# A change to a kernel

A Trainium2 kernel in Tile. Each change is traced through the code before it is run; then its result is given, and at the end why.

## The inputs

From the reference program:

~~~python
D_MODEL = 1024
BATCH = 1
SEQ = 1024
DEPTH = 1
CHUNK = 64
GLA_HEADS = 4
GLA_DK = D_MODEL // 2 // GLA_HEADS
GLA_DV = D_MODEL // GLA_HEADS
GLA_QK = GLA_HEADS * GLA_DK
GLA_V = GLA_HEADS * GLA_DV
GLA_GATE_RANK = 16
GLA_TAU = 16.0
SGU_GROUPS = 4
SGU_BLOCK = 128
SGU_WIDTH = D_MODEL
SGU_DG = SGU_WIDTH // SGU_GROUPS
D_FF = -(-8 * D_MODEL // (3 * 256)) * 256
EPS = 1e-6
IN_SPLITS = (GLA_QK, GLA_QK, GLA_V, GLA_V, GLA_GATE_RANK,
             SGU_WIDTH, SGU_WIDTH, D_MODEL, D_MODEL)
D_IN = int(sum(IN_SPLITS))
IN_OFFSETS = tuple(int(o) for o in np.cumsum(IN_SPLITS)[:-1])
kernel_name = "hybrid_gla_sgu_swiglu_sandwich"
_drawn_inputs = setup_inputs
def setup_inputs(seed: int = 0) -> dict:
    key = jax.random.key(seed)
    ks = jax.random.split(key, 20)
    L = DEPTH
    nrm = jax.random.normal
    def gain(k, shape):
        return 1.0 + 0.05 * nrm(k, shape, jnp.float32)
    return {
        "x": nrm(ks[0], (BATCH, SEQ, D_MODEL), jnp.float32),
        "norm_pre_mix": gain(ks[1], (L, D_MODEL)),
        "w_in": nrm(ks[2], (L, D_MODEL, D_IN), jnp.float32) * D_MODEL ** -0.5,
        "w_gate_up": nrm(ks[3], (L, GLA_GATE_RANK, GLA_QK), jnp.float32) * GLA_GATE_RANK ** -0.5,
        "b_gate": 0.01 * nrm(ks[4], (L, GLA_QK), jnp.float32),
        "gla_norm": gain(ks[5], (L, GLA_HEADS, GLA_DV)),
        "sgu_ln_g": gain(ks[6], (L, SGU_GROUPS, SGU_DG)),
        "sgu_ln_b": 0.02 * nrm(ks[7], (L, SGU_GROUPS, SGU_DG), jnp.float32),
        "w_spatial": nrm(ks[8], (L, SGU_GROUPS, SGU_BLOCK, SGU_BLOCK), jnp.float32) * SGU_BLOCK ** -0.5,
        "b_spatial": 1.0 + 0.02 * nrm(ks[9], (L, SGU_GROUPS, SGU_BLOCK), jnp.float32),
        "w_branch_gla": nrm(ks[10], (L, GLA_V, D_MODEL), jnp.float32) * GLA_V ** -0.5,
        "w_branch_sgu": nrm(ks[11], (L, SGU_WIDTH, D_MODEL), jnp.float32) * SGU_WIDTH ** -0.5,
        "w_out": nrm(ks[12], (L, D_MODEL, D_MODEL), jnp.float32) * D_MODEL ** -0.5,
        "norm_post_mix": gain(ks[13], (L, D_MODEL)),
        "norm_pre_ffn": gain(ks[14], (L, D_MODEL)),
        "w_ffn_in": nrm(ks[15], (L, D_MODEL, 2 * D_FF), jnp.float32) * D_MODEL ** -0.5,
        "w_ffn_out": nrm(ks[16], (L, D_FF, D_MODEL), jnp.float32) * D_FF ** -0.5,
        "norm_post_ffn": gain(ks[17], (L, D_MODEL)),
    }
def setup_inputs(seed=0):
    import zlib
    import numpy as np
    out = dict(_drawn_inputs(seed))
    spreads = {}
    factors = {}
    for name, (base, spread) in spreads.items():
        noise = np.random.default_rng([zlib.crc32(name.encode()), seed]).standard_normal(out[name].shape)
        drawn = base * np.exp(spread * noise) if base else spread * noise
        out[name] = __import__('jax').numpy.asarray(drawn.astype(out[name].dtype))
    for name, factor in factors.items():
        out[name] = (out[name] * factor).astype(out[name].dtype)
    return out
~~~

## The kernel

This version passes the check below.

~~~python
from contextlib import ExitStack
import concourse.bass as bass
import concourse.tile as tile
from concourse import mybir
from concourse.masks import make_identity
from concourse._compat import with_exitstack
F32 = mybir.dt.float32
F32R = mybir.dt.float32r
AF = mybir.ActivationFunctionType
ALU = mybir.AluOpType
PSUM = bass.MemoryType.PSUM
DRAM = bass.MemoryType.DRAM
P = 128
D = 1024
S = 1024
KT = D // P
NT = S // P
HEADS = 4
DK = 128
DV = 256
DFF = 2816
NF = DFF // P
EPS = 1e-6
OQ, OK, OV, OR, OA, OU, OSV, OG1, OG2 = 0, 512, 1024, 2048, 3072, 3088, 4112, 5136, 6160
@with_exitstack
def hybrid_block(ctx, tc, I, out):
    nc = tc.nc
    x = I["x"][0]
    w_in = I["w_in"][0]
    cst = ctx.enter_context(tc.tile_pool(name="cst", bufs=1))
    pa = ctx.enter_context(tc.tile_pool(name="pa", bufs=14))
    pw = ctx.enter_context(tc.tile_pool(name="pw", bufs=4))
    pr = ctx.enter_context(tc.tile_pool(name="pr", bufs=4))
    pl = ctx.enter_context(tc.tile_pool(name="pl", bufs=2))
    px = ctx.enter_context(tc.tile_pool(name="px", bufs=11))
    py = ctx.enter_context(tc.tile_pool(name="py", bufs=2))
    pst = ctx.enter_context(tc.tile_pool(name="pst", bufs=3))
    pm = ctx.enter_context(tc.tile_pool(name="pm", bufs=8))
    ps = ctx.enter_context(tc.tile_pool(name="ps", bufs=4, space=PSUM))
    pt = ctx.enter_context(tc.tile_pool(name="pt", bufs=4, space=PSUM))
    pd = ctx.enter_context(tc.tile_pool(name="pd", bufs=1, space=DRAM))
    def dram(name, shape):
        return pd.tile(shape, F32, tag=name, name=name)
    kd_d = dram("kd_d", [HEADS, P, S])
    u_d = dram("u_d", [KT, P, S])
    o_d = dram("o_d", [KT, P, S])
    g1_d = dram("g1_d", [KT, P, S])
    g2_d = dram("g2_d", [KT, P, S])
    yg_d = dram("yg_d", [KT, P, S])
    ys_d = dram("ys_d", [KT, P, S])
    m_d = dram("m_d", [KT, P, S])
    x1_d = dram("x1_d", [NT, P, D])
    f_d = dram("f_d", [2, NF, P, 512])
    def big(dt, name):
        return pa.tile([P, 4, 512], dt, tag="A", name=name)
    def slot(name, shape=(P, 1024), dt=F32):
        return px.tile(list(shape), dt, tag="X", name=name)
    def load(name, src, shape=(P, 1024)):
        t = pl.tile(list(shape), F32, tag="L", name=name)
        nc.sync.dma_start(out=t, in_=src)
        return t
    def bank(name):
        return ps.tile([P, 512], F32, tag="mm", name=name)
    def tbank(name):
        return pt.tile([P, 512], F32, tag="tp", name=name)
    def small(name, shape):
        return pm.tile(shape, F32, tag="m", name=name)
    def split(hi, lo, src):
        nc.scalar.activation(hi, src, AF.Copy)
        nc.vector.tensor_tensor(out=lo, in0=src, in1=hi, op=ALU.subtract)
    def by4(t):
        return t.rearrange("p (a b) -> p a b", a=4)
    def gain(name):
        return load(f"gain_{name}", I[name][0][None, :].broadcast_to([P, 1024]))
    mhalf = cst.tile([P, 8], F32, name="mhalf")
    nc.gpsimd.memset(mhalf, -0.5)
    ident = cst.tile([P, P], F32, name="ident")
    make_identity(nc, ident)
    def power(rs):
        nc.gpsimd.tensor_tensor(out=rs, in0=rs, in1=mhalf[:, : rs.shape[-1]], op=ALU.pow)
    def rsqrt_mean(ss, n, name):
        rs = small(f"rs_{name}", [P, ss.shape[-1]])
        nc.vector.tensor_scalar(out=rs, in0=ss, scalar1=1.0 / n, scalar2=EPS, op0=ALU.mult, op1=ALU.add)
        power(rs)
        return rs
    def prod3(acc, lh, ll, rh, rl, first, last, onto=False):
        nc.tensor.matmul(acc, lhsT=lh, rhs=rh, start=first, stop=False, skip_group_check=onto)
        nc.tensor.matmul(acc, lhsT=lh, rhs=rl, start=False, stop=False, skip_group_check=onto)
        nc.tensor.matmul(acc, lhsT=ll, rhs=rh, start=False, stop=last, skip_group_check=onto)
    class Background:
        def __init__(self):
            self.tasks = []
        def add(self, gen):
            self.tasks.append(gen)
            return gen
        def step(self, n):
            while n > 0 and self.tasks:
                try:
                    next(self.tasks[0])
                    n -= 1
                except StopIteration:
                    self.tasks.pop(0)
        def need(self, gen):
            while any(t is gen for t in self.tasks):
                self.step(1)
        def drain(self):
            while self.tasks:
                self.step(1)
    bg = Background()
    class Operands:
        def __init__(self, name):
            self.name = name
            self.raw = {}
            self.hl = {}
        def quad(self, r, c):
            if (r, c) not in self.raw:
                self.raw[r, c] = big(F32, f"{self.name}raw{r}{c}")
            return self.raw[r, c]
        def put(self, m, src, cols):
            if m not in self.hl:
                self.hl[m] = (big(F32R, f"{self.name}h{m}"), big(F32R, f"{self.name}l{m}"))
            hi, lo = self.hl[m]
            split(hi[:, :, cols], lo[:, :, cols], src)
        def tile(self, row, tt):
            r = tt // 4
            cols = slice((tt % 4) * P, (tt % 4) * P + P)
            for c in range(2):
                b = tbank(f"tp_{self.name}{tt}{c}")
                for j in range(4):
                    nc.tensor.transpose(b[:, j * P : (j + 1) * P], row[:, (c * 4 + j) * P : (c * 4 + j + 1) * P], ident)
                nc.scalar.activation(self.quad(r, c)[:, :, cols], by4(b), AF.Copy)
        def sum(self, m, x, y, op, cols, eng):
            t = py.tile([P, 4, P], F32, tag="Y", name=f"{self.name}s{m}")
            eng.tensor_tensor(out=t, in0=x[:, :, cols], in1=y[:, :, cols], op=op)
            self.put(m, t, cols)
        def second(self, tt):
            cols = slice((tt % 4) * P, (tt % 4) * P + P)
            self.put(4, self.raw[1, 1][:, :, cols], cols)
            self.sum(2, self.raw[1, 0], self.raw[1, 1], ALU.add, cols, nc.vector)
        def first(self, tt):
            cols = slice((tt % 4) * P, (tt % 4) * P + P)
            self.put(3, self.raw[0, 0][:, :, cols], cols)
        def sum5(self, tt):
            cols = slice((tt % 4) * P, (tt % 4) * P + P)
            self.sum(5, self.raw[0, 0], self.raw[0, 1], ALU.add, cols, nc.vector)
        def sum1(self, tt):
            cols = slice((tt % 4) * P, (tt % 4) * P + P)
            self.sum(1, self.raw[0, 0], self.raw[1, 1], ALU.add, cols, nc.gpsimd)
        def rest(self):
            a11, a12, a21, a22 = self.raw[0, 0], self.raw[0, 1], self.raw[1, 0], self.raw[1, 1]
            s7 = [slot(f"{self.name}s7{i}", (P, 2, 512)) for i in range(2)]
            self.last = nc.gpsimd.tensor_tensor(out=a21, in0=a21, in1=a11, op=ALU.subtract)
            for i in range(2):
                two = slice(2 * i, 2 * i + 2)
                nc.vector.tensor_tensor(out=s7[i], in0=a12[:, two], in1=a22[:, two], op=ALU.subtract)
            hi, lo = big(F32R, f"{self.name}h6"), big(F32R, f"{self.name}l6")
            self.hl[6] = (hi, lo)
            for i in range(2):
                two = slice(2 * i, 2 * i + 2)
                split(hi[:, two], lo[:, two], a21[:, two])
            hi, lo = big(F32R, f"{self.name}h7"), big(F32R, f"{self.name}l7")
            self.hl[7] = (hi, lo)
            for i in range(2):
                two = slice(2 * i, 2 * i + 2)
                split(hi[:, two], lo[:, two], s7[i])
            self.raw = {}
    ORDER = (4, 2, 3, 5, 1, 6, 7)
    class Pair:
        def __init__(self, name, W, c0, c1, done):
            self.name, self.W, self.c0, self.c1, self.done = name, W, c0, c1, done
            self.w = {}
            self.raw = None
            self.park = {}
            self.out = [None, None]
        def fetch(self):
            self.raw = []
            for k in range(2):
                t = pr.tile([P, 4, 256], F32, tag="raw", name=f"raw_{self.name}{k}")
                rows = self.W[k * 512 : (k + 1) * 512, :].rearrange("(k p) c -> p k c", p=P)
                if self.c1 == self.c0 + P:
                    nc.sync.dma_start(out=t, in_=rows[:, :, self.c0 : self.c0 + 256])
                else:
                    nc.sync.dma_start(out=t[:, :, 0:P], in_=rows[:, :, self.c0 : self.c0 + P])
                    nc.sync.dma_start(out=t[:, :, P:256], in_=rows[:, :, self.c1 : self.c1 + P])
                self.raw.append(t)
        def prepare(self, m):
            a, b = self.raw
            w11, w12, w21, w22 = a[:, :, 0:P], a[:, :, P:256], b[:, :, 0:P], b[:, :, P:256]
            ops = {2: (w11,), 5: (w22,), 4: (w21, w11, ALU.subtract), 3: (w12, w22, ALU.subtract),
                   1: (w11, w22, ALU.add), 6: (w11, w12, ALU.add), 7: (w21, w22, ALU.add)}[m]
            src = ops[0]
            if len(ops) == 3:
                src = py.tile([P, 4, P], F32, tag="Y", name=f"wsum_{self.name}{m}")
                nc.vector.tensor_tensor(out=src, in0=ops[0], in1=ops[1], op=ops[2])
            w = pw.tile([P, 2, 4, P], F32R, tag="w", name=f"w_{self.name}{m}")
            split(w[:, 0], w[:, 1], src)
            self.w[m] = w
        def product(self, m, A):
            hi, lo = A.hl[m]
            w = self.w.pop(m)
            base = {6: 3, 7: 1}.get(m)
            acc = self.park[base, "bank"] if base else bank(f"{self.name}_m{m}")
            for k in range(4):
                prod3(acc, w[:, 0, k], w[:, 1, k], hi[:, k], lo[:, k], base is None and k == 0, k == 3, base is not None)
            self.collect(m, acc)
        def collect(self, m, acc):
            pk = self.park
            T1, T2 = slice(0, 512), slice(512, 1024)
            def emit(col, half, in0, in1):
                if self.out[col] is None:
                    self.out[col] = slot(f"{self.name}_o{col}")
                o = self.out[col][:, T2 if half else T1]
                nc.vector.tensor_tensor(out=o, in0=in0, in1=in1, op=ALU.add)
                self.done(self, col, half, o)
            if m == 4:
                pk["a"] = slot(f"{self.name}_pa", (P, 2, 512))
                nc.scalar.activation(pk["a"][:, 0], acc, AF.Copy)
            elif m == 2:
                nc.scalar.activation(pk["a"][:, 1], acc, AF.Copy)
                emit(0, 1, acc, pk["a"][:, 0])
            elif m == 3:
                pk[3, "bank"] = acc
            elif m == 5:
                pk["b"] = slot(f"{self.name}_pb", (P, 2, 512))
                nc.scalar.activation(pk["b"][:, 0], acc, AF.Copy)
                emit(1, 0, pk[3, "bank"], pk["b"][:, 0])
                nc.vector.tensor_tensor(out=pk["a"][:, 0], in0=pk["a"][:, 0], in1=pk["b"][:, 0], op=ALU.subtract)
            elif m == 1:
                pk[1, "bank"] = acc
                nc.scalar.activation(pk["b"][:, 1], acc, AF.Copy)
                nc.vector.tensor_tensor(out=pk["b"][:, 1], in0=pk["b"][:, 1], in1=pk["a"][:, 1], op=ALU.subtract)
            elif m == 6:
                emit(1, 1, acc, pk["b"][:, 1])
            elif m == 7:
                emit(0, 0, acc, pk["a"][:, 0])
                self.park = None
    LEAD = 2
    class Stream:
        def __init__(self, pairs, A, twin):
            self.A = A
            self.todo = []
            self.hold = 11 if twin else 0
            if twin:
                a, b = pairs[:2]
                for g in ((4, 2), (3,), (5,)):
                    self.todo += [(p, m) for p in (a, b) for m in g]
                self.todo += [(p, m) for m in (1, 6, 7) for p in (a, b)]
                pairs = pairs[2:]
            for p in pairs:
                self.todo += [(p, m) for m in ORDER]
            self.order = []
            for p, _ in self.todo:
                if p not in self.order:
                    self.order.append(p)
            self.at = 0
            self.ready = 0
            self.fetched = 0
        def fetch(self, n):
            while self.fetched < min(n, len(self.order)):
                self.order[self.fetched].fetch()
                self.fetched += 1
        def prepare(self, n):
            while self.ready < min(n, len(self.todo)):
                p, m = self.todo[self.ready]
                self.fetch(self.order.index(p) + 1)
                p.prepare(m)
                self.ready += 1
        def run(self, n=None, fill=0):
            end = len(self.todo) if n is None else min(len(self.todo), self.at + n)
            while self.at < end:
                p, m = self.todo[self.at]
                self.prepare(self.at + 1 + LEAD)
                if self.at >= self.hold:
                    self.fetch(self.order.index(p) + 2)
                p.product(m, self.A)
                self.at += 1
                bg.step(fill)
    ones = cst.tile([P, 1], F32, name="ones")
    nc.vector.memset(ones, 1.0)
    zero = cst.tile([P, 1], F32, name="zero")
    nc.vector.memset(zero, 0.0)
    later = cst.tile([P, P], F32, name="later")
    nc.gpsimd.memset(later, 0.0)
    nc.gpsimd.memset(later[0:64, 0:64], 1.0 / 16)
    nc.gpsimd.memset(later[64:128, 64:128], 1.0 / 16)
    nc.gpsimd.affine_select(out=later, in_=later, pattern=[[-1, P]], compare_op=ALU.is_gt, fill=0.0, base=0,
                            channel_multiplier=1)
    laterr = cst.tile([P, P], F32R, name="laterr")
    nc.vector.tensor_copy(laterr, later)
    chunks = cst.tile([P, 2], F32, name="chunks")
    nc.vector.memset(chunks, 0.0)
    nc.vector.memset(chunks[0:64, 0:1], 1.0 / 16)
    nc.vector.memset(chunks[64:128, 1:2], 1.0 / 16)
    chunksr = cst.tile([P, 2], F32R, name="chunksr")
    nc.vector.tensor_copy(chunksr, chunks)
    decay = cst.tile([P, HEADS, NT * 2], F32, name="decay")
    vecs = cst.tile([P, 24], F32, name="vecs")
    ln_g, ln_b, gn = vecs[:, 0:8], vecs[:, 8:16], vecs[:, 16:24]
    A = Operands("a")
    def norm_tile(tt):
        xt = xts[tt]
        a = slot(f"a_{tt}")
        ss = small(f"ss_{tt}", [P, 1])
        nc.scalar.activation(a, xt, AF.Square, accum_out=ss)
        rs = rsqrt_mean(ss, D, f"a{tt}")
        nc.vector.scalar_tensor_tensor(out=a, in0=xt, scalar=rs, in1=g_pre, op0=ALU.mult, op1=ALU.mult)
        A.tile(a, tt)
    def store(dst, t):
        nc.gpsimd.dma_start(out=dst, in_=t)
    def to_dram(func, dst, base):
        def done(p, col, half, o):
            nc.scalar.activation(o, o, func)
            if (col, half) in ((0, 0), (1, 1)):
                store(dst[base + col], p.out[col])
        return done
    heads = [dict() for _ in range(HEADS)]
    groups = [dict() for _ in range(4)]
    def kq_done(h):
        def done(p, col, half, o):
            if col == 1:
                nc.scalar.activation(o, o, AF.Copy, scale=DK ** -0.5)
            if (col, half) == (0, 0):
                heads[h]["k"], heads[h]["q"] = p.out
                heads[h]["kt"] = bg.add(k_rows(h))
        return done
    def v_done(h):
        def done(p, col, half, o):
            if (col, half) == (0, 0):
                heads[h]["vT"] = p.out
                heads[h]["scan"] = bg.add(scan(h))
        return done
    def r_done(h):
        def done(p, col, half, o):
            nc.scalar.activation(o, o, AF.Silu)
            if (col, half) in ((0, 0), (1, 1)):
                bg.need(heads[h]["scan"])
                t = load(f"ot_{h}{col}", o_d[h * 2 + col])
                nc.vector.tensor_tensor(out=t, in0=t, in1=p.out[col], op=ALU.mult)
                store(yg_d[h * 2 + col], t)
        return done
    def sv_done(g):
        def done(p, col, half, o):
            nc.scalar.activation(o, o, AF.Gelu_apprx_tanh)
            if (col, half) == (0, 0):
                groups[g]["vT"] = p.out
                bg.add(spatial(g))
        return done
    def low_rank():
        with tc.issue_after(A.last.ins):
            wa = slot("wa", (P, KT, 16))
            nc.gpsimd.dma_start(out=wa, in_=w_in[:, OA : OA + 16].rearrange("(k p) c -> p k c", p=P))
            wah = slot("wah", (P, KT, 64), F32R)
            nc.gpsimd.tensor_copy(wah, zero.broadcast_to([P, KT * 64]).rearrange("p (k c) -> p k c", k=KT))
            al = slot("al", (96, S))
            nc.gpsimd.memset(al[64:96, :], 1.0)
            wg = slot("wg", (96, 512))
            nc.gpsimd.memset(wg, 0.0)
            nc.gpsimd.dma_start(out=wg[0:16, :], in_=I["w_gate_up"][0])
            nc.gpsimd.dma_start(out=wg[32:48, :], in_=I["w_gate_up"][0])
            nc.gpsimd.dma_start(out=wg[64:65, :], in_=I["b_gate"][0:1, :])
            vr = slot("vr", (24, P))
            nc.gpsimd.dma_start(out=vr[0:8], in_=I["sgu_ln_g"][0].rearrange("g (c p) -> (g c) p", p=P))
            nc.gpsimd.dma_start(out=vr[8:16], in_=I["sgu_ln_b"][0].rearrange("g (c p) -> (g c) p", p=P))
            nc.gpsimd.dma_start(out=vr[16:24], in_=I["gla_norm"][0].rearrange("g (c p) -> (g c) p", p=P))
        split(wah[:, :, 0:16], wah[:, :, 32:48], wa)
        b = tbank("vecT")
        nc.tensor.transpose(b[:, 0:24], vr, ident[0:24, 0:24])
        nc.vector.tensor_copy(vecs, b[:, 0:24])
        for half in range(2):
            acc = bank(f"al_{half}")
            terms = ((3, 0), (7, 1), (4, 1)) if half == 0 else ((6, 0), (3, 0), (4, 1))
            n = 0
            for m, c in terms:
                hi, lo = A.hl[m]
                for k in range(4):
                    for part in (hi, lo):
                        nc.tensor.matmul(acc[0:64], lhsT=wah[:, c * 4 + k, :], rhs=part[:, k], start=n == 0,
                                         stop=n == 23)
                        n += 1
            nc.scalar.activation(al[0:64, half * 512 : half * 512 + 512], acc[0:64], AF.Copy)
        return al, wg
    def decays(al, wg):
        lh = slot("lh", (P, 1024), F32R)
        ll = slot("ll", (P, 1024), F32R)
        e = slot("e")
        for h in range(HEADS):
            lgs = []
            for q in range(2):
                lg = tbank(f"lg_{h}{q}")
                lgs.append(lg)
                for j in range(4):
                    tt = q * 4 + j
                    nc.tensor.matmul(lg[:, j * P : (j + 1) * P], lhsT=al[:, tt * P : (tt + 1) * P],
                                     rhs=wg[:, h * P : (h + 1) * P], start=True, stop=True)
                nc.scalar.activation(e[:, q * 512 : q * 512 + 512], lg, AF.Abs)
            yield
            yield
            nc.scalar.activation(e, e, AF.Exp, scale=-1.0)
            nc.scalar.activation(e, e, AF.Ln, bias=ones)
            for q in range(2):
                cols = slice(q * 512, q * 512 + 512)
                nc.vector.scalar_tensor_tensor(out=e[:, cols], in0=lgs[q], scalar=0.0, in1=e[:, cols], op0=ALU.min,
                                               op1=ALU.subtract)
            split(lh, ll, e)
            for _ in range(6):
                yield
            tot = tbank(f"tot_{h}")
            for tt in range(NT):
                for part, first in ((lh, True), (ll, False)):
                    nc.tensor.matmul(tot[:, 2 * tt : 2 * tt + 2], lhsT=part[:, tt * P : (tt + 1) * P], rhs=chunksr,
                                     start=first, stop=not first)
            nc.scalar.activation(decay[:, h], tot[:, 0 : NT * 2], AF.Exp)
            yield
            yield
            kd = slot(f"kd_{h}")
            for q in range(2):
                cols = slice(q * 512, q * 512 + 512)
                gg = tbank(f"gg_{h}{q}")
                nc.tensor.matmul(gg, lhsT=laterr, rhs=lh[:, cols], start=True, stop=False)
                nc.tensor.matmul(gg, lhsT=laterr, rhs=ll[:, cols], start=False, stop=True)
                nc.scalar.activation(kd[:, cols], gg, AF.Exp)
            store(kd_d[h], kd)
            yield
    def k_rows(h):
        bg.need(heads[0]["decays"])
        kd = load(f"kdl_{h}", kd_d[h])
        kk = slot(f"kk_{h}")
        for q in range(2):
            b = tbank(f"kt_{h}{q}")
            for j in range(4):
                tt = q * 4 + j
                nc.tensor.transpose(b[:, j * P : (j + 1) * P], heads[h]["k"][:, tt * P : (tt + 1) * P], ident)
            cols = slice(q * 512, q * 512 + 512)
            nc.vector.tensor_tensor(out=kk[:, cols], in0=b, in1=kd[:, cols], op=ALU.mult)
            yield
        heads[h]["kk"] = kk
    def scan(h):
        hd = heads[h]
        v = [None, None]
        state = None
        o = None
        def rows(half):
            v[half] = slot(f"v_{h}{half}", (P, 4, DV))
            for q in range(2):
                b = tbank(f"vt_{h}{half}{q}")
                for j in range(2):
                    tt = half * 4 + q * 2 + j
                    for c in range(2):
                        nc.tensor.transpose(b[:, (j * 2 + c) * P : (j * 2 + c + 1) * P],
                                            hd["vT"][c][:, tt * P : (tt + 1) * P], ident)
                nc.scalar.activation(v[half][:, q * 2 : q * 2 + 2, :], b.rearrange("p (a b) -> p a b", a=2), AF.Copy)
                yield
        def update(tt):
            ubs = [tbank(f"u_{h}{tt}{c}") for c in range(2)]
            for j in range(2):
                for c in range(2):
                    part = slice(c * 64, c * 64 + 64)
                    nc.tensor.matmul(ubs[c][:, j * DV : (j + 1) * DV],
                                     lhsT=hd["kk"][part, (tt + j) * P : (tt + j + 1) * P],
                                     rhs=v[(tt + j) // 4][part, (tt + j) % 4, :], start=True, stop=True)
            return ubs
        for half in range(2):
            yield from rows(half)
        on = None
        for tt in range(NT):
            if tt % 2 == 0:
                ubs = update(tt)
                yield
            sts = []
            for c in range(2):
                st = pst.tile([P, DV], F32, tag="st", name=f"st_{h}{tt}{c}")
                u = ubs[c][:, (tt % 2) * DV : (tt % 2) * DV + DV]
                if state is None:
                    nc.vector.tensor_copy(st, u)
                else:
                    i = tt * 2 + c
                    nc.vector.scalar_tensor_tensor(out=st, in0=state, scalar=decay[:, h, i : i + 1], in1=u,
                                                   op0=ALU.mult, op1=ALU.add)
                state = st
                sts.append(st)
            yield
            if tt % 2 == 0:
                o = tbank(f"o_{h}{tt}")
            oc = slice((tt % 2) * DV, (tt % 2) * DV + DV)
            for c in range(2):
                t0 = tt * P + c * 64
                nc.tensor.matmul(o[c * 64 : c * 64 + 64, oc], lhsT=hd["q"][:, t0 : t0 + 64], rhs=sts[c], start=True,
                                 stop=True)
            yield
            if tt % 4 == 0:
                on = slot(f"on_{h}{tt}", (P, 4, DV))
            if tt % 2 == 1:
                ss = small(f"sso_{h}{tt}", [P, 2])
                for j in range(2):
                    nc.scalar.activation(on[:, tt % 4 - 1 + j, :], o[:, j * DV : (j + 1) * DV], AF.Square,
                                         accum_out=ss[:, j : j + 1])
                rs = rsqrt_mean(ss, DV, f"o{h}{tt}")
                for j in range(2):
                    nc.vector.tensor_scalar(out=on[:, tt % 4 - 1 + j, :], in0=o[:, j * DV : (j + 1) * DV],
                                            scalar1=rs[:, j : j + 1], scalar2=None, op0=ALU.mult)
                yield
                yield
            if tt % 4 == 3:
                half = tt // 4
                oT = slot(f"oT_{h}{half}", (P, 2, 512))
                for c in range(2):
                    b = tbank(f"ot_{h}{half}{c}")
                    for j in range(4):
                        nc.tensor.transpose(b[:, j * P : (j + 1) * P], on[:, j, c * P : (c + 1) * P], ident)
                    nc.scalar.activation(oT[:, c], b, AF.Copy, scale=gn[:, h * 2 + c : h * 2 + c + 1])
                    yield
                store(o_d[h * 2 : h * 2 + 2, :, half * 512 : half * 512 + 512].rearrange("k p t -> p k t"), oT)
    def mixer_constants():
        wsp = slot("wsp", (P, 4, P))
        nc.sync.dma_start(out=wsp, in_=I["w_spatial"][0].rearrange("g i j -> i g j"))
        for _ in range(4):
            yield
        wT = cst.tile([P, 4, P], F32, name="wT")
        groups[0]["wT"] = wT
        b = tbank("wspT")
        for g in range(4):
            nc.tensor.transpose(b[:, g * P : (g + 1) * P], wsp[:, g], ident)
        nc.vector.tensor_copy(wT, by4(b))
        nc.vector.memset(wT[64:128, :, 0:64], 0.0)
        yield
        allone = slot("allone", (P, P))
        nc.vector.memset(allone, 1.0)
        rb = tbank("rowsum")
        nc.tensor.matmul(rb, lhsT=allone, rhs=wT.rearrange("p a b -> p (a b)"), start=True, stop=True)
        bsp = slot("bsp", (P, 4, P))
        nc.sync.dma_start(out=bsp, in_=I["b_spatial"][0:1].broadcast_to([P, 4, P]))
        bias = slot("bias", (P, 8, P))
        groups[0]["bias"] = bias
        for ct in range(8):
            g = ct // 2
            nc.vector.scalar_tensor_tensor(out=bias[:, ct], in0=rb[:, g * P : (g + 1) * P],
                                           scalar=ln_b[:, ct : ct + 1], in1=bsp[:, g], op0=ALU.mult, op1=ALU.add)
        yield
    def spatial(g):
        vT = groups[g]["vT"]
        wT, bias = groups[0]["wT"], groups[0]["bias"]
        vns = []
        for half in range(2):
            vn = slot(f"vn_{g}{half}", (P, 4, DV))
            for q in range(2):
                b = tbank(f"st_{g}{half}{q}")
                for j in range(2):
                    tt = half * 4 + q * 2 + j
                    for c in range(2):
                        nc.tensor.transpose(b[:, (j * 2 + c) * P : (j * 2 + c + 1) * P],
                                            vT[c][:, tt * P : (tt + 1) * P], ident)
                mv = small(f"mv_{g}{half}{q}", [P, 2, 2])
                bs = small(f"bs_{g}{half}{q}", [P, 2, 6])
                for j in range(2):
                    nc.vector.bn_stats(out=bs[:, j], in_=b[:, j * DV : (j + 1) * DV])
                    nc.vector.bn_aggr(out=mv[:, j], in_=bs[:, j])
                rs = small(f"rsv_{g}{half}{q}", [P, 2])
                nc.vector.tensor_scalar(out=rs, in0=mv[:, :, 1], scalar1=EPS, scalar2=None, op0=ALU.add)
                power(rs)
                for j in range(2):
                    nc.vector.tensor_scalar(out=vn[:, q * 2 + j], in0=b[:, j * DV : (j + 1) * DV],
                                            scalar1=mv[:, j, 0:1], scalar2=rs[:, j : j + 1], op0=ALU.subtract,
                                            op1=ALU.mult)
                yield
            vns.append(vn)
        for half in range(2):
            vn = vns[half]
            ut = load(f"ut_{g}{half}", u_d[g * 2 : g * 2 + 2, :, half * 512 : half * 512 + 512].rearrange("k p t -> p k t"),
                      (P, 2, 512))
            y = slot(f"ys_{g}{half}", (P, 2, 512))
            for c in range(2):
                ct = g * 2 + c
                mb = tbank(f"mx_{g}{half}{c}")
                for j in range(4):
                    nc.tensor.matmul(mb[:, j * P : (j + 1) * P], lhsT=vn[:, j, c * P : (c + 1) * P], rhs=wT[:, g],
                                     start=True, stop=True)
                nc.vector.scalar_tensor_tensor(out=by4(y[:, c]), in0=by4(mb), scalar=ln_g[:, ct : ct + 1],
                                               in1=bias[:, ct : ct + 1, :].broadcast_to([P, 4, P]), op0=ALU.mult,
                                               op1=ALU.add)
                yield
            nc.vector.tensor_tensor(out=y, in0=y, in1=ut, op=ALU.mult)
            store(ys_d[g * 2 : g * 2 + 2, :, half * 512 : half * 512 + 512].rearrange("k p t -> p k t"), y)
    def pair(kind, i):
        off, dst, func = {"su": (OU, u_d, AF.Gelu_apprx_tanh), "g1": (OG1, g1_d, AF.Sigmoid),
                          "g2": (OG2, g2_d, AF.Sigmoid), "v": (OV, None, None), "r": (OR, None, None),
                          "sv": (OSV, None, None), "kq": (OK, None, None)}[kind]
        done = {"kq": kq_done, "v": v_done, "r": r_done, "sv": sv_done}
        d = done[kind](i) if kind in done else to_dram(func, dst, i * 2)
        if kind == "kq":
            return Pair(f"kq{i}", w_in, OK + i * P, OQ + i * P, d)
        return Pair(f"{kind}{i}", w_in, off + i * 256, off + i * 256 + P, d)
    plan = [("su", 0), ("su", 1), ("kq", 0), ("v", 0), ("kq", 1), ("v", 1), ("su", 2), ("kq", 2), ("v", 2), ("su", 3),
            ("kq", 3), ("v", 3), ("g1", 0), ("r", 0), ("sv", 0), ("g1", 1), ("r", 1), ("sv", 1), ("g1", 2), ("r", 2),
            ("sv", 2), ("g1", 3), ("r", 3), ("sv", 3), ("g2", 0), ("g2", 1), ("g2", 2), ("g2", 3)]
    stream = Stream([pair(k, i) for k, i in plan], A, True)
    xts = {}
    with tc.manual_schedule(engines={mybir.EngineType.SP}):
        g_row = slot("g_row", (1, D))
        nc.sync.dma_start(out=g_row, in_=I["norm_pre_mix"][0:1, :])
        for q in (2, 3, 0, 1):
            xx = pa.tile([P, 2, D], F32, tag="A", name=f"xx_{q}")
            for i in range(2):
                tt = q * 2 + i
                nc.sync.dma_start(out=xx[:, i], in_=x[tt * P : (tt + 1) * P, :])
                xts[tt] = xx[:, i]
                if tt == 7:
                    stream.fetch(1)
                if tt == 1:
                    stream.fetch(2)
    one_row = slot("one_row", (1, P))
    nc.vector.memset(one_row, 1.0)
    g_pre = slot("g_pre")
    for j in range(2):
        b = tbank(f"gb_{j}")
        nc.tensor.matmul(b, lhsT=one_row, rhs=g_row[:, j * 512 : j * 512 + 512], start=True, stop=True)
        nc.scalar.activation(g_pre[:, j * 512 : j * 512 + 512], b, AF.Copy)
    for tt in (4, 5, 6, 7, 0, 1, 2, 3):
        norm_tile(tt)
        if tt > 3:
            A.second(tt)
        else:
            A.first(tt)
        if tt == 7:
            stream.prepare(2)
        if tt == 1:
            stream.prepare(4)
            stream.run(1)
    stream.run(3)
    stream.prepare(6)
    stream.run(2)
    for tt in (0, 1, 2, 3):
        A.sum5(tt)
    stream.run(1)
    for tt in (0, 1, 2, 3):
        A.sum1(tt)
    stream.run(1)
    A.rest()
    stream.run(6)
    heads[0]["decays"] = bg.add(decays(*low_rank()))
    stream.run(70, 2)
    bg.add(mixer_constants())
    stream.run(None, 2)
    bg.drain()
    def weights(W, c0, tag):
        ws = []
        for i in range(2):
            raw = pr.tile([P, 4, 256], F32, tag="raw", name=f"raw_{tag}{i}")
            nc.sync.dma_start(out=raw, in_=W[i * 512 : (i + 1) * 512, c0 : c0 + 256].rearrange("(k p) c -> p k c", p=P))
            for j in range(2):
                w = pw.tile([P, 2, 2, 256], F32R, tag="w", name=f"w_{tag}{i}{j}")
                split(w[:, 0], w[:, 1], raw[:, 2 * j : 2 * j + 2])
                ws.append(w)
        return ws
    def col_tile(A, ws, c, half, name):
        acc = bank(name)
        cols = slice(c * P, c * P + P)
        for kt in range(KT):
            hi, lo = A[kt // 4][half]
            w = ws[kt // 2]
            prod3(acc, w[:, 0, kt % 2, cols], w[:, 1, kt % 2, cols], hi[:, kt % 4, :], lo[:, kt % 4, :],
                  kt == 0, kt == KT - 1)
        return acc
    def load_quads(src, name, halves):
        A = [[None, None], [None, None]]
        for half in halves:
            for q in range(2):
                hi, lo = big(F32R, f"{name}h{q}{half}"), big(F32R, f"{name}l{q}{half}")
                A[q][half] = (hi, lo)
                for i in range(2):
                    k0 = q * 4 + i * 2
                    t = load(f"{name}r{q}{half}{i}",
                             src[k0 : k0 + 2, :, half * 512 : half * 512 + 512].rearrange("k p t -> p k t"), (P, 2, 512))
                    split(hi[:, i * 2 : i * 2 + 2], lo[:, i * 2 : i * 2 + 2], t)
        return A
    ysT = load_quads(ys_d, "ys", (0, 1))
    wb = I["w_branch_sgu"][0]
    for j in range(4):
        w = weights(wb, j * 256, f"bs{j}")
        for c in range(2):
            ct = j * 2 + c
            gt = slot(f"g2t_{ct}")
            nc.sync.dma_start(out=gt, in_=g2_d[ct])
            for half in range(2):
                acc = col_tile(ysT, w, c, half, f"bs_{ct}{half}")
                cols = slice(half * 512, half * 512 + 512)
                nc.vector.tensor_tensor(out=gt[:, cols], in0=acc, in1=gt[:, cols], op=ALU.mult)
            store(m_d[ct], gt)
    ygT = load_quads(yg_d, "yg", (1, 0))
    wb = I["w_branch_gla"][0]
    mT = [[None, None], [None, None]]
    for j in range(4):
        w = weights(wb, j * 256, f"bg{j}")
        for half in (1, 0):
            if j % 2 == 0:
                mT[j // 2][half] = (big(F32R, f"mh{j}{half}"), big(F32R, f"ml{j}{half}"))
            hi, lo = mT[j // 2][half]
            for c in range(2):
                ct = j * 2 + c
                acc = col_tile(ygT, w, c, half, f"bg_{ct}{half}")
                gt = slot(f"g1t_{ct}{half}", (P, 2, 512))
                cols = slice(half * 512, half * 512 + 512)
                nc.sync.dma_start(out=gt[:, 0], in_=g1_d[ct, :, cols])
                nc.sync.dma_start(out=gt[:, 1], in_=m_d[ct, :, cols])
                m = py.tile([P, 512], F32, tag="Y", name=f"m_{ct}{half}")
                nc.vector.tensor_tensor(out=m, in0=acc, in1=gt[:, 0], op=ALU.mult)
                nc.vector.tensor_tensor(out=m, in0=m, in1=gt[:, 1], op=ALU.add)
                split(hi[:, ct % 4], lo[:, ct % 4], m)
    def wide_weights(W, rows, j, tag, pools):
        ws = []
        for i in range(0, len(rows), 2):
            raw = pr.tile([P, 2, 512], F32, tag="raw", name=f"raw_{tag}{i}")
            r0 = rows[i] * P
            nc.sync.dma_start(out=raw, in_=W[r0 : r0 + 2 * P, j * 512 : (j + 1) * 512].rearrange("(k p) c -> p k c", p=P))
            for k in range(2):
                pool, tg = pools(rows[i + k])
                w = pool.tile([P, 2, 512], F32R, tag=tg, name=f"w_{tag}{i + k}")
                split(w[:, 0], w[:, 1], raw[:, k])
                ws.append(w)
        return ws
    def scaled_half(mix, ss, acc, j, g):
        cols = slice(j * 512, j * 512 + 512)
        junk = py.tile([P, 512], F32, tag="Y", name="junk")
        nc.scalar.activation(junk, acc, AF.Square, accum_out=ss[:, j : j + 1])
        nc.vector.tensor_tensor(out=mix[:, cols], in0=acc, in1=g[:, cols], op=ALU.mult)
    def both(ss, name):
        nc.vector.tensor_tensor(out=ss[:, 2:3], in0=ss[:, 0:1], in1=ss[:, 1:2], op=ALU.add)
        return rsqrt_mean(ss[:, 2:3], D, name)
    def gain_slot(name):
        t = slot(f"gain_{name}")
        nc.sync.dma_start(out=t, in_=I[name][0:1, :].broadcast_to([P, D]))
        return t
    g_pm = gain_slot("norm_post_mix")
    g_pf = gain_slot("norm_pre_ffn")
    Hs = Operands("h")
    wf = I["w_ffn_in"][0]
    fpend = {}
    def f_done(i):
        def done(p, col, half, o):
            if col == 0:
                nc.scalar.activation(o, o, AF.Silu)
            if half in fpend.setdefault(i, {}):
                a, b = p.out[0], p.out[1]
                cols = slice(half * 512, half * 512 + 512)
                nc.vector.tensor_tensor(out=a[:, cols], in0=a[:, cols], in1=b[:, cols], op=ALU.mult)
                store(f_d[half, i], a[:, cols])
            fpend[i][half] = True
        return done
    fstream = Stream([Pair(f"f{i}", wf, i * P, DFF + i * P, f_done(i)) for i in range(NF)], Hs, True)
    mixes = {}
    wo = I["w_out"][0]
    late = []
    for half, j, fin in ((1, 0, False), (1, 1, True), (0, 1, False), (0, 0, True)):
        w = wide_weights(wo, list(range(KT)), j, f"wo{half}{j}", lambda k: (pw, "w") if k < 4 else (px, "X"))
        for tt in range(half * 4, half * 4 + 4):
            acc = bank(f"wo_{tt}{j}")
            c = slice((tt % 4) * P, (tt % 4) * P + P)
            for kt in range(KT):
                hi, lo = mT[kt // 4][half]
                prod3(acc, hi[:, kt % 4, c], lo[:, kt % 4, c], w[kt][:, 0], w[kt][:, 1], kt == 0, kt == KT - 1)
                if kt == 3 and len(late) >= (2 if fin else 1):
                    late.pop(0)()
            if not fin:
                mixes[tt] = (slot(f"mix_{tt}"), small(f"ssm_{tt}", [P, 4]))
            if tt == 3 and fin:
                fstream.prepare(2)
            mix, ss = mixes[tt]
            scaled_half(mix, ss, acc, j, g_pm)
            if fin:
                xt = load(f"xr_{tt}", x[tt * P : (tt + 1) * P, :])
                rs = both(ss, f"pm{tt}")
                nc.vector.scalar_tensor_tensor(out=xt, in0=mix, scalar=rs, in1=xt, op0=ALU.mult, op1=ALU.add)
                store(x1_d[tt], xt)
                nc.scalar.activation(mix, xt, AF.Square, accum_out=ss[:, 3:4])
                rs = rsqrt_mean(ss[:, 3:4], D, f"pf{tt}")
                nc.vector.scalar_tensor_tensor(out=mix, in0=xt, scalar=rs, in1=g_pf, op0=ALU.mult, op1=ALU.mult)
                def after(mix=mix, tt=tt):
                    Hs.tile(mix, tt)
                    if tt > 3:
                        Hs.second(tt)
                    else:
                        Hs.first(tt)
                late.append(after)
    fstream.run(1)
    late.pop(0)()
    fstream.run(2)
    late.pop(0)()
    fstream.prepare(6)
    for tt in range(4):
        Hs.sum5(tt)
    fstream.run(2)
    for tt in range(4):
        Hs.sum1(tt)
    fstream.run(1)
    Hs.rest()
    fstream.run()
    g_po = gain_slot("norm_post_ffn")
    w2 = I["w_ffn_out"][0]
    HOLD = 4
    mixes = {}
    def load_f(half):
        fT = []
        for f0 in range(0, NF, 4):
            n = min(4, NF - f0)
            hi, lo = big(F32R, f"fh{half}{f0}"), big(F32R, f"fl{half}{f0}")
            for i in range(0, n, 2):
                t = load(f"fr{half}{f0}{i}", f_d[half, f0 + i : f0 + i + 2].rearrange("k p t -> p k t"), (P, 2, 512))
                split(hi[:, i : i + 2], lo[:, i : i + 2], t)
            fT.append((hi, lo))
        return fT
    fT = load_f(1)
    for half, j, fin in ((1, 0, False), (1, 1, True), (0, 1, False), (0, 0, True)):
        w = []
        accs = [bank(f"fo_{half}{j}{t}") for t in range(4)]
        def fmul(f, t):
            hi, lo = fT[f // 4]
            prod3(accs[t], hi[:, f % 4, t * P : (t + 1) * P], lo[:, f % 4, t * P : (t + 1) * P], w[f][:, 0],
                  w[f][:, 1], f == 0, f == NF - 1)
        last = half == 0 and fin
        cut = NF - HOLD if last else NF - 2
        for f in range(0, NF, 2):
            w += wide_weights(w2, [f, f + 1], j, f"w2{half}{j}{f}", lambda k: (px, "X") if last and k >= cut else (pw, "w"))
            if f < cut:
                for ff in (f, f + 1):
                    for t in range(4):
                        fmul(ff, t)
        now = fT
        if fin and half == 1:
            nxt = load_f(0)
        for t in range(4):
            tt = half * 4 + t
            fT = now
            for f in range(cut, NF):
                fmul(f, t)
            if not fin:
                mixes[tt] = (slot(f"y_{tt}"), small(f"ssy_{tt}", [P, 3]))
            mix, ss = mixes[tt]
            scaled_half(mix, ss, accs[t], j, g_po)
            if fin:
                if half == 1 or t > 1:
                    xt = slot(f"x1_{tt}")
                    nc.sync.dma_start(out=xt, in_=x1_d[tt])
                else:
                    xt = load(f"x1_{tt}", x1_d[tt])
                rs = both(ss, f"po{tt}")
                for q in (1, 0):
                    cols = slice(q * 512, q * 512 + 512)
                    nc.vector.scalar_tensor_tensor(out=xt[:, cols], in0=mix[:, cols], scalar=rs, in1=xt[:, cols],
                                                   op0=ALU.mult, op1=ALU.add)
                    if last:
                        nc.sync.dma_start(out=out[0, tt * P : (tt + 1) * P, cols], in_=xt[:, cols])
                if not last:
                    store(out[0, tt * P : (tt + 1) * P, :], xt)
        if fin and half == 1:
            fT = nxt
_INS = ["x", "norm_pre_mix", "w_in", "w_gate_up", "b_gate", "gla_norm", "sgu_ln_g", "sgu_ln_b", "w_spatial",
        "b_spatial", "w_branch_gla", "w_branch_sgu", "w_out", "norm_post_mix", "norm_pre_ffn", "w_ffn_in",
        "w_ffn_out", "norm_post_ffn"]
def kernel(**inputs):
    import numpy as np
    import concourse.bacc as bacc
    from concourse.bass_utils import run_bass_kernel_spmd as run
    nc = bacc.Bacc("TRN2", target_bir_lowering=False, num_devices=1)
    arrays, I = {}, {}
    for n in _INS:
        a = np.ascontiguousarray(inputs[n])
        arrays[f"in_{n}"] = a
        I[n] = nc.dram_tensor(f"in_{n}", a.shape, mybir.dt.from_np(a.dtype), kind="ExternalInput").ap()
    out = nc.dram_tensor("out_0", (1, S, D), F32, kind="ExternalOutput").ap()
    with tile.TileContext(nc, schedule_with_timeline_sim=True) as tc:
        hybrid_block(tc, I, out)
    r = run(nc, [arrays], core_ids=[0])
    return r.results[0]["out_0"]
~~~

## The check

Each version is built for the chip and then run in the instruction-level simulator with its race detector on. The run must end, and the outputs must be finite and agree with the reference within bounds. A version can fail by a data race, a semaphore race, a deadlock, NaN or inf, wrong values, a read of memory that it has not written, or a refusal by the build. The simulator fills memory that was never written with NaN and refuses most reads of bytes that still belong to an earlier tile. Tile gives a tile its slot at its first write; tiles of one tag take their slots in the order in which the code first writes them, while other ready work may be reordered; a deadlock over slots is found when the kernel is built.

## Change 1, to the kernel above

~~~diff
--- before.py
+++ after.py
@@ -279,7 +279,7 @@
     nc.vector.memset(ones, 1.0)
     zero = cst.tile([P, 1], F32, name="zero")
     nc.vector.memset(zero, 0.0)
-    later = cst.tile([P, P], F32, name="later")
+    later = slot("later", (P, P))
     nc.gpsimd.memset(later, 0.0)
     nc.gpsimd.memset(later[0:64, 0:64], 1.0 / 16)
     nc.gpsimd.memset(later[64:128, 64:128], 1.0 / 16)
@@ -287,12 +287,13 @@
                             channel_multiplier=1)
     laterr = cst.tile([P, P], F32R, name="laterr")
     nc.vector.tensor_copy(laterr, later)
-    chunks = cst.tile([P, 2], F32, name="chunks")
-    nc.vector.memset(chunks, 0.0)
-    nc.vector.memset(chunks[0:64, 0:1], 1.0 / 16)
-    nc.vector.memset(chunks[64:128, 1:2], 1.0 / 16)
-    chunksr = cst.tile([P, 2], F32R, name="chunksr")
-    nc.vector.tensor_copy(chunksr, chunks)
+    ind = slot("ind", (P, NT, 16))
+    nc.gpsimd.memset(ind, 0.0)
+    for tt in range(NT):
+        nc.gpsimd.memset(ind[0:64, tt, 2 * tt : 2 * tt + 1], 1.0 / 16)
+        nc.gpsimd.memset(ind[64:128, tt, 2 * tt + 1 : 2 * tt + 2], 1.0 / 16)
+    indr = cst.tile([P, NT, 16], F32R, name="indr")
+    nc.gpsimd.tensor_copy(indr, ind)
     decay = cst.tile([P, HEADS, NT * 2], F32, name="decay")
     vecs = cst.tile([P, 24], F32, name="vecs")
     ln_g, ln_b, gn = vecs[:, 0:8], vecs[:, 8:16], vecs[:, 16:24]
@@ -407,10 +408,14 @@
             tot = tbank(f"tot_{h}")
             for tt in range(NT):
                 for part, first in ((lh, True), (ll, False)):
-                    nc.tensor.matmul(tot[:, 2 * tt : 2 * tt + 2], lhsT=part[:, tt * P : (tt + 1) * P], rhs=chunksr,
-                                     start=first, stop=not first)
-            nc.scalar.activation(decay[:, h], tot[:, 0 : NT * 2], AF.Exp)
-            yield
+                    nc.tensor.matmul(tot[0:16, 0:P], lhsT=indr[:, tt], rhs=part[:, tt * P : (tt + 1) * P],
+                                     start=first and tt == 0, stop=not first and tt == NT - 1)
+            dec = py.tile([16, P], F32, tag="Y", name=f"dec_{h}")
+            nc.scalar.activation(dec, tot[0:16, 0:P], AF.Exp)
+            yield
+            yield
+            nc.tensor.transpose(tot[:, 256:272], dec, ident[0:16, 0:16])
+            nc.vector.tensor_copy(decay[:, h], tot[:, 256:272])
             yield
             kd = slot(f"kd_{h}")
             for q in range(2):
@@ -424,23 +429,26 @@
     def k_rows(h):
         bg.need(heads[0]["decays"])
         kd = load(f"kdl_{h}", kd_d[h])
-        kk = slot(f"kk_{h}")
         for q in range(2):
             b = tbank(f"kt_{h}{q}")
             for j in range(4):
                 tt = q * 4 + j
                 nc.tensor.transpose(b[:, j * P : (j + 1) * P], heads[h]["k"][:, tt * P : (tt + 1) * P], ident)
             cols = slice(q * 512, q * 512 + 512)
-            nc.vector.tensor_tensor(out=kk[:, cols], in0=b, in1=kd[:, cols], op=ALU.mult)
-            yield
-        heads[h]["kk"] = kk
+            nc.vector.tensor_tensor(out=kd[:, cols], in0=b, in1=kd[:, cols], op=ALU.mult)
+            yield
+        kh, kl = slot(f"kh_{h}", (P, 1024), F32R), slot(f"kl_{h}", (P, 1024), F32R)
+        split(kh, kl, kd)
+        heads[h]["kk"] = (kh, kl)
+        yield
     def scan(h):
         hd = heads[h]
         v = [None, None]
         state = None
         o = None
         def rows(half):
-            v[half] = slot(f"v_{h}{half}", (P, 4, DV))
+            vh, vl = slot(f"vh_{h}{half}", (P, 4, DV), F32R), slot(f"vl_{h}{half}", (P, 4, DV), F32R)
+            v[half] = (vh, vl)
             for q in range(2):
                 b = tbank(f"vt_{h}{half}{q}")
                 for j in range(2):
@@ -448,21 +456,23 @@
                     for c in range(2):
                         nc.tensor.transpose(b[:, (j * 2 + c) * P : (j * 2 + c + 1) * P],
                                             hd["vT"][c][:, tt * P : (tt + 1) * P], ident)
-                nc.scalar.activation(v[half][:, q * 2 : q * 2 + 2, :], b.rearrange("p (a b) -> p a b", a=2), AF.Copy)
+                two = slice(q * 2, q * 2 + 2)
+                split(vh[:, two], vl[:, two], b.rearrange("p (a b) -> p a b", a=2))
                 yield
         def update(tt):
             ubs = [tbank(f"u_{h}{tt}{c}") for c in range(2)]
             for j in range(2):
                 for c in range(2):
                     part = slice(c * 64, c * 64 + 64)
-                    nc.tensor.matmul(ubs[c][:, j * DV : (j + 1) * DV],
-                                     lhsT=hd["kk"][part, (tt + j) * P : (tt + j + 1) * P],
-                                     rhs=v[(tt + j) // 4][part, (tt + j) % 4, :], start=True, stop=True)
+                    kh, kl = (k[part, (tt + j) * P : (tt + j + 1) * P] for k in hd["kk"])
+                    vh, vl = (t[part, (tt + j) % 4, :] for t in v[tt // 4])
+                    prod3(ubs[c][:, j * DV : (j + 1) * DV], kh, kl, vh, vl, True, True)
             return ubs
-        for half in range(2):
-            yield from rows(half)
+        yield from rows(0)
         on = None
         for tt in range(NT):
+            if tt == 2:
+                yield from rows(1)
             if tt % 2 == 0:
                 ubs = update(tt)
                 yield
~~~

### Trace

1. Hunks in order.
 - `later` moves from `cst` to `px` tag "X" (11 slots of 4 KiB).
 - `chunks`/`chunksr` become `ind` (X) and `indr` (`cst`, [128, 8, 16] F32R).
 - In `decays`, `tot` becomes a [16, 128] accumulation. `dec` (`py` tag "Y", 2 slots) holds its exp, and a transpose into `tot[:, 256:272]` feeds `decay`. One yield is added per head.
 - `k_rows` drops `kk`, multiplies in place in `kd` (tag "L"), then writes `kh` and `kl` (two X slots), with one more yield.
 - `scan.rows` writes `vh` and `vl` (two X slots per half).
 - `update` uses `prod3` on 64-partition slices.
 - `rows(1)` moves to `tt == 2`.

2. Constants. `later` and `ind` are first written ahead of `g_row`, and their last readers are the copies to `laterr` and `indr`, so both slots free early. `indr` is 512 bytes, what `later` left behind in `cst`. `indr` is made by a gpsimd copy into F32R, the form `wah` already takes. For tt=0 columns 0 and 1 are set; for tt=3, 6 and 7; for tt=7, 14 and 15, inside 16. All are written after the full memset. This closes.

3. Is `tot` still the chunk sum? `lh[:, tt*P:...]` is [token, dk], and `lhsT=indr[:, tt]` is [token, 16], so the output is [16, 128]. Trip tt=0 starts with `lh`; the group stops at tt=7 with `ll`. Other trips add zeros outside rows 2tt and 2tt+1. Transposing [16, 128] with `ident[0:16, 0:16]` gives [128, 16], the shape of `decay[:, h]`. The accumulation has ended before the transpose clears bits in that bank. Values hold.

4. Can `dec` jam tag "Y"? Between its write and its transpose lie two yields; `bg.step(2)` runs two per product, so one product and at most one `prepare` (one `wsum`) intervenes. Two slots suffice. This closes.

5. `update` arithmetic: tt is even, so `v[tt // 4]` equals the old `v[(tt + j) // 4]`. Each group of three matmuls finishes before the next `start=True` in its bank. c=0 and c=1 are different row tiles but use `ubs[0]` and `ubs[1]`, two banks, which meets the warning of the Trainium skill's PSUM page about row tiles sharing a bank. `split` from `b` gives VectorE one PSUM input only. This closes.

6. In-place `kd` is elementwise on the same columns, and the split follows both halves. `heads[h]["kk"]` is set before the last yield, and `scan(h)` queues behind in the FIFO. This closes too.

7. Tag X needs a count, since `kk` (1) became 2 and each v half became 2. Fourteen products run before `decays` is added: 1+3+2+1+1+6. Number the following products from 1: kq0 is 1–7, v0 8–14, kq1 15–21, v1 22–28, su2 29–35. After product n come generator calls 2n−1 and 2n; StopIteration consumes no call.
 `decays` per head yields 2 + 6 + 3 + 1 = 12, so 48 calls end after product 24. `k_rows(0)` takes calls 49, 50 and 51 (51 writes `kh`, `kl`). `scan(0)` begins at call 52, after product 26, writing `vh_00`, `vl_00`.

8. Live X tiles earlier. At call 48: k0, q0, the two vT0, k1, q1, v1's `pa` and `o0`, `lh`, `ll`, `kd_3`: 11, which just fits (`e` is dead after its split, `al` and `wg` after call 37).
 At call 51 k0 is dead after its transposes: q0, vT0×2, k1, q1, `pa`, `pb`, `o0`, `o1`, `kh`, `kl` = 11. At call 52 `vh_00` and `vl_00` would be 12 and 13. Is that a deadlock? Products 27 (m=6) and 28 (m=7) read `pb` and `pa` and write `o1`, `o0`, already allocated; they need no new X slot and nothing from the scan. They can run ahead and free both. That place closes.

9. Next first write: product 29, su2 m=4, `pk["a"] = slot(...)`, written by `nc.scalar.activation(pk["a"][:, 0], acc, AF.Copy)`. The scan calls issued by then are c1 (call 52), c2–c3 (after 27) and c4–c5 (after 28). c5 is only the first two `o` matmuls. `on` is first written at c8, after product 30; `vh_01` at c10, after product 31. Both come later than su2's `pa` in tag order.
 Holders at product 29: q0; vT0a, vT0b; k1, q1; vT1a, vT1b; `kh_0`, `kl_0`; `vh_00`, `vl_00`. That is 11 of 11, so `pa` is the twelfth.

10. Can any holder free without a later X tile?
 - vT0a/b: last read by `rows(1)`, now at `if tt == 2`. These transposes need only tbanks, so the reads might run early. Take each bank in order: `o_00` holds one pt bank until Square and then `tensor_scalar` have read it and written `on`, which is an X tile behind `pa`. `vt_01` q0 and q1 take two more. That gives the transposes of both q values their banks: q0 covers tt=4,5 and q1 covers tt=6,7, for both c.

11. That corrects the first impression that vT0 is stuck: all eight transposes of `rows(1)` can finish into two banks, because the readers of vT0 are the transposes and not the splits. Are PE dependencies clear? vT0, `ident` and two free tbanks are all that is needed; `u_00` banks free once the `st` tiles of tt=0 and 1 are written (three `st` slots, which free as the `o` matmuls read them). So if the scheduler lets those ready transposes pass, vT0a and vT0b free two slots: su2 `pa` and su2 `o0` (product 30, m=2) go in.

12. Continue in tag order: `pa`, `o0`, then `on_00` (c8, after product 30), then `vh_01`, `vl_01` (c10), then su2's `pb`, `o1` (product 32, m=5). Holders after `pa` and `o0`: q0, k1, q1, vT1×2, `kh_0`, `kl_0`, `vh_00`, `vl_00`, `pa`, `o0` = 11. `on_00` is the twelfth.
 - `vh_00`/`vl_00` need `update(2)`, which needs two banks; `o_00`, `vt_01` q0 and q1 hold three of four (the first waits for `on`, the others for `vh_01`). One bank is left, `u_2` c=1 gets none, and both c read these tiles.
 - `kh_0`, `kl_0`, q0 last until tt=7.
 - k1, q1, vT1 wait for `k_rows(1)` and `scan(1)`, whose tbanks come later in tag order.
 - `pa` is last read at m=7 and `o0` at its store after m=7; m=5 must first write `pb`, an X tile behind `on`.
 Nothing can free, so the wait closes on itself.

13. Calibration with the version before: `kk` is one slot, v two in all, vT0 dead after c4, and decays end at call 44; at product 29 the live set is q0, k1, q1, vT1×2, `kk`, two v and `on` = 9, leaving room for `pa` and `o0`. The count agrees with the passing code.

14. Ranking: arithmetic, banks and tag Y hold. The X slots run out around su2 with `on_00` blocked behind eleven holders. It follows from the code's first-write order, so it does not depend on timing. The forecast is a slot deadlock found at build.

Verdict before the run: it deadlocks (chance of passing: 6 in 100).

### Result

The version deadlocked.

~~~text
DeadlockException: Deadlock detected!
Tile on_00_1625 (needed by I-1653, InstActivation from kernel.py::505) is waiting for a slot of tag 'X' of pool 'px' (bufs=11); all of that tag's slots are held by kh_0_1524, kl_0_1525, kq0_o1_889, kq1_o0_1227, kq1_o1_1286, su2_o0_1649, su2_pa_1623, v1_o0_1416, v1_o1_1487, vh_00_1528, vl_00_1529.
Tile u_021_1719 (needed by I-1723, InstMatmult from kernel.py::87) is waiting for a slot of tag 'tp' of pool 'pt' (bufs=4); all of that tag's slots are held by o_00_1596, u_020_1718, vt_010_1680, vt_011_1687.
Tile kq2_m2_1866 (needed by I-1867, InstMatmult from kernel.py::87) is waiting for a slot of tag 'mm' of pool 'ps' (bufs=4); all of that tag's slots are held by kq2_m4_1827, su2_m1_1741, su2_m3_1665, su2_m5_1699.
Tile w_kq25_1863 (needed by I-1864, InstActivation from kernel.py::69) is waiting for a slot of tag 'w' of pool 'pw' (bufs=4); all of that tag's slots are held by w_kq22_1793, w_kq23_1820, w_su26_1696, w_su27_1738.
Tile wsum_kq27_1946 (needed by I-1947, InstTensorTensor from kernel.py::194) is waiting for a slot of tag 'Y' of pool 'py' (bufs=2); all of that tag's slots are held by wsum_kq21_1889, wsum_kq26_1914.
Tile raw_su31_2043 (needed by I-2044, InstDMACopy from kernel.py::181) is waiting for a slot of tag 'raw' of pool 'pr' (bufs=4); all of that tag's slots are held by raw_kq21_1607, raw_su30_2041, raw_v20_1823, raw_v21_1825.
If the tiles on a line above must be live at the same time, raise bufs= for their tag or give some of them another tag.
  line 879, in kernel: with tile.TileContext(nc, schedule_with_timeline_sim=True) as tc:
~~~

## Trying a fix

Step 12 found this: `on_00_1625` waits for tag "X" of `px`; all 11 slots are held, two by `su2_pa_1623` and `su2_o0_1649`, four by head 1's early `kq1` and `v1` outputs. A repair must delay those four and shorten the list; `kl` fits tag "L".

~~~diff
--- before.py
+++ after.py
@@ -438,5 +438,6 @@
             nc.vector.tensor_tensor(out=kd[:, cols], in0=b, in1=kd[:, cols], op=ALU.mult)
             yield
-        kh, kl = slot(f"kh_{h}", (P, 1024), F32R), slot(f"kl_{h}", (P, 1024), F32R)
+        kh = slot(f"kh_{h}", (P, 1024), F32R)
+        kl = pl.tile([P, 1024], F32R, tag="L", name=f"kl_{h}")
         split(kh, kl, kd)
         heads[h]["kk"] = (kh, kl)
@@ -600,6 +601,6 @@
             return Pair(f"kq{i}", w_in, OK + i * P, OQ + i * P, d)
         return Pair(f"{kind}{i}", w_in, off + i * 256, off + i * 256 + P, d)
-    plan = [("su", 0), ("su", 1), ("kq", 0), ("v", 0), ("kq", 1), ("v", 1), ("su", 2), ("kq", 2), ("v", 2), ("su", 3),
-            ("kq", 3), ("v", 3), ("g1", 0), ("r", 0), ("sv", 0), ("g1", 1), ("r", 1), ("sv", 1), ("g1", 2), ("r", 2),
+    plan = [("su", 0), ("su", 1), ("kq", 0), ("v", 0), ("su", 2), ("su", 3), ("kq", 1), ("v", 1), ("g1", 0), ("kq", 2),
+            ("v", 2), ("g1", 1), ("kq", 3), ("v", 3), ("r", 0), ("sv", 0), ("r", 1), ("sv", 1), ("g1", 2), ("r", 2),
             ("sv", 2), ("g1", 3), ("r", 3), ("sv", 3), ("g2", 0), ("g2", 1), ("g2", 2), ("g2", 3)]
     stream = Stream([pair(k, i) for k, i in plan], A, True)
@@ -648,5 +649,5 @@
     stream.run(6)
     heads[0]["decays"] = bg.add(decays(*low_rank()))
-    stream.run(70, 2)
+    stream.run(84, 2)
     bg.add(mixer_constants())
     stream.run(None, 2)
~~~

Products 29 to 42 now build `kq1` and `v1`. When `on_00` is first written, q0, two vT0, `kh_0`, two v tiles, `pa` and `o0` hold eight slots, so it is the ninth. Later excesses are covered by vT0 transposes and `update(2)`. The count 84 keeps `mixer_constants` behind all four scans and ahead of `spatial`. Risks are tag "L", where `kl` stays through a scan, the later `sv` stretch, and numerics that the deadlock hid. Chance of passing: 77 in 100.

The patched version passed the check.

The build and the check passed, so the deadlock at `on_00` is gone; the patched version was not run on a chip. The patch cures the fault and keeps the change. It gives up the early `kq1` and `v1` and one tag "L" slot per scan. No run tested any of the three hunks alone. "must delay those four and shorten the list" is too strong: with `kl` in "X", `on_00` would be only the tenth tile.

## Why change 1 failed

The rule is first-write slot order, from the stated check and the message: a tile that waits for a slot of its tag holds back each tile of the tag written later, so some holder must be able to free without any of those. In the kernel before the change, `on_00` was first written at call 56, after product 28, ahead of su2's `pa`; with it, nine of the 11 slots were held at product 29, so `pa` and `o0` found room. That order and that room protected these lines.

On a chip. The build stops while the instructions are being ordered, so no program exists and nothing reaches a chip.

The trace in hindsight. The forecast was right, by the right cause. Step 12 decided it: its eleven holders are the message's eleven. Step 11's correction is also borne out: vT0 is absent from the holders, while `vt_010` and `vt_011` hold banks. One small false step: 12 says "`kh_0`, `kl_0`, q0 last until tt=7". That holds for q0, but the last read of `kh_0` and `kl_0` is issued by `update(6)`. The conclusion is unaffected. The counts of steps 7 to 9 and 13 recount correctly. The deadlock left steps 3 to 6 unsettled; the patched version keeps the lines they judge, apart from the tag of `kl`, and passed, which agrees with their conclusions.

To carry over. When a change doubles tiles in a shared tag or delays a background generator, list that tag's tiles in first-write order and check, wherever the tag is full, that some holder can free without a tile of the tag written later, counting the PSUM banks that its last readers need.
